# A change to a kernel

A Trainium2 kernel in Tile for eight cores. Each change is traced through the code before it is run; then its result is given, and at the end why.

## The inputs

From the reference program:

~~~python
D_MODEL = 2048
BATCH = 1
SEQ = 256
DEPTH = 2
CTX_LEN = 256
GRID_W = 64
W_A = 1024
HEAD_DIM = 64
N_HEADS = W_A // HEAD_DIM
W_B = 1024
POOL_WINDOWS = (2, 4, 8, 16)
N_POOL_GROUPS = len(POOL_WINDOWS)
POOL_GROUP_W = W_B // N_POOL_GROUPS
R_DECAY = 64
R_ICLR = 64
R_VRES = 32
NORM_EPS = 1e-6
GN_EPS = HEAD_DIM * 1e-5
OFF_RKV = 0
OFF_POOL = OFF_RKV + 3 * W_A
OFF_GATE_A = OFF_POOL + W_B
OFF_GATE_B = OFF_GATE_A + W_A
OFF_DECAY = OFF_GATE_B + W_B
OFF_ICLR = OFF_DECAY + 2 * R_DECAY
OFF_MERGE = OFF_ICLR + 2 * R_ICLR
IN_WIDTH = OFF_MERGE + 2 * D_MODEL
kernel_name = 'hybrid_bi_rwkv7_multipool_prefix_dit'
~~~

The reference program's inputs, by name, type and shape, before any split over the cores:

~~~text
x: bfloat16 [1, 256, 2048]
c: bfloat16 [1, 2048]
ctx: bfloat16 [1, 256, 2048]
c_ctx: bfloat16 [2048]
ada_w: bfloat16 [2, 2048, 6144]
ada_b: bfloat16 [2, 6144]
norm_g: bfloat16 [2, 2048]
w_in: bfloat16 [2, 2048, 10496]
tok_mu: bfloat16 [2, 3, 1024]
decay_w0: bfloat16 [2, 2, 1024]
decay_lora_b: bfloat16 [2, 2, 64, 1024]
iclr_a0: bfloat16 [2, 2, 1024]
iclr_lora_b: bfloat16 [2, 2, 64, 1024]
key_k: bfloat16 [2, 1024]
key_a: bfloat16 [2, 2, 1024]
bonus_rk: bfloat16 [2, 2, 16, 64]
gn_w: bfloat16 [2, 1024]
gn_b: bfloat16 [2, 1024]
vres_v0: bfloat16 [1, 1024]
vres_lora_a: bfloat16 [1, 2048, 32]
vres_lora_b: bfloat16 [1, 32, 1024]
pool_w: bfloat16 [2, 4, 256, 256]
pool_scale: bfloat16 [2, 1024]
w_out_a: bfloat16 [2, 1024, 2048]
w_out_b: bfloat16 [2, 1024, 2048]
w_out: bfloat16 [2, 2048, 2048]
final_g: bfloat16 [2048]
~~~

## The kernel

This version passes the check below.

~~~python
import math
from itertools import chain
import ml_dtypes
import numpy as np
import concourse.bass as bass
import concourse.tile as tile
from concourse import mybir
from concourse.kernels.custom_comms.mesh import tile_mesh_allgather_device
F32 = mybir.dt.float32
BF = mybir.dt.bfloat16
I32 = mybir.dt.int32
ALU = mybir.AluOpType
ACT = mybir.ActivationFunctionType
RG = [list(range(8))]
CSIG = math.exp(-0.5)
OFF_RKV, OFF_POOL, OFF_GA, OFF_GB, OFF_DEC, OFF_ICLR, OFF_MRG = 0, 3072, 4096, 5120, 6144, 6272, 6400
ALL8 = ("core_a", "core_b", "hbm")
CTX, LAT = 0, 1
def input_shard_spec():
    return {
        "ada_b": (None, None),
        "norm_g": (None, ALL8),
        "tok_mu": (None, None, ALL8),
        "decay_w0": (None, None, ALL8),
        "decay_lora_b": (None, None, None, ALL8),
        "iclr_a0": (None, None, ALL8),
        "iclr_lora_b": (None, None, None, ALL8),
        "key_k": (None, ALL8),
        "key_a": (None, None, ALL8),
        "bonus_rk": (None, None, ALL8, None),
        "gn_w": (None, ALL8),
        "gn_b": (None, ALL8),
        "vres_v0": (None, ALL8),
        "vres_lora_b": (None, None, ALL8),
        "pool_w": (None, ("core_a", "core_b"), None, "hbm"),
        "pool_scale": (None, ALL8),
        "w_out_a": (None, None, ALL8),
        "w_out_b": (None, None, ALL8),
        "w_out": (None, None, ALL8),
        "final_g": (ALL8,),
    }
def _tables():
    p = np.arange(128)[:, None] % 64
    f = np.arange(64)[None, :]
    eye = (p == f).astype(np.float32)
    m = [2.0 * (f < p), 2.0 * (f > p), f >= p, f <= p]
    for s in (1, 2, 4, 8, 16, 32):
        m.append(eye - 1.0 * ((p // (2 * s) == f // (2 * s)) & (p // s != f // s)))
    m.append(eye)
    masks = np.concatenate([np.asarray(a, np.float32) for a in m], axis=1)
    ident = np.eye(128, dtype=np.float32)
    blk = np.kron(np.eye(2), np.ones((64, 64))).astype(np.float32)
    ones = np.ones((128, 128), np.float32)
    blk2 = np.kron(np.eye(2), np.ones((64, 1))).astype(np.float32)
    cb = np.concatenate([masks, ident, blk, ones, blk2], axis=1).astype(ml_dtypes.bfloat16)
    pm = np.zeros((8, 256, 256), np.float32)
    for c in range(8):
        win = (2, 4, 8, 16)[c // 2]
        left = win // 2
        for t in range(256):
            lo, hi = max(t - left, 0), min(t + win - left, 256)
            pm[c, lo:hi, t] += 1.0 / (hi - lo)
            pm[c, t, t] -= 1.0
    pm = pm.reshape(8, 2, 128, 256).transpose(0, 2, 1, 3)
    return cb, np.ascontiguousarray(pm).astype(ml_dtypes.bfloat16)
def kernel(tc: tile.TileContext, ins: dict, outs: list) -> None:
    nc = tc.nc
    V, S, G, T = nc.vector, nc.scalar, nc.gpsimd, nc.tensor
    out = outs[0]
    pid = nc.sync.partition_id()
    vpid = nc.vector.partition_id()
    q4 = vpid // 2
    off_lat = nc.vector.snap(67 + (2 * (q4 % 2) - 1 - 65 * (q4 // 2) + 130 * (q4 // 3)))
    off_ctx = nc.vector.snap(1 + (2 * (vpid // 4) - 1))
    cbn, pmn = _tables()
    d_cb = nc.inline_tensor(cbn, name="tab_cb")
    d_pm = nc.inline_tensor(pmn, name="tab_pm")
    from contextlib import ExitStack
    es = ExitStack()
    with es:
        cp = es.enter_context(tc.sbuf_pool(name="const", bufs=1))
        wp = es.enter_context(tc.sbuf_pool(name="wts", bufs=1))
        xp = es.enter_context(tc.sbuf_pool(name="xn", bufs=1))
        sp = es.enter_context(tc.sbuf_pool(name="work", bufs=1))
        pmm = es.enter_context(tc.psum_pool(name="pmm", bufs=2))
        psc = es.enter_context(tc.psum_pool(name="psc", bufs=3))
        def tl(name, shape=(128, 256), dt=F32, tag=None, pool=None, bufs=None):
            kw = {} if bufs is None else {"bufs": bufs}
            return (pool or sp).tile(list(shape), dt, name=name, tag=tag or name, **kw)
        def ps1(name, shape, dt=F32):
            return psc.tile(list(shape), dt, name=name, tag="ps")
        def ps2(name, shape):
            return psc.tile(list(shape), F32, name=name, tag="ps2", bufs=1)
        def load(dst, src, eng=None):
            (eng or nc.sync).dma_start(out=dst, in_=src)
        cb = cp.tile([128, 11 * 64 + 386], BF, name="cb")
        load(cb[:, 704:1090], d_cb[:, 704:1090], nc.scalar)
        tdum = cp.tile([1, 2], F32, name="tdum")
        V.memset(tdum[:], 0.0)
        S.activation(tdum[:], tdum[:], ACT.Tanh)
        mk = [cb[:, 64 * i:64 * i + 64] for i in range(11)]
        Ls, Us, Ui, Li = mk[:4]
        lev = dict(zip((1, 2, 4, 8, 16, 32), mk[4:10]))
        id64 = mk[10]
        ident, blk, ones, blk2 = cb[:, 704:832], cb[:, 832:960], cb[:, 960:1088], cb[:, 1088:1090]
        hld = []
        for st in range(2):
            src = (ins["ctx"], ins["x"])[st]
            xo = tl(f"xo{st}", (128, 2, 256), BF)
            load(xo[:], src[0, :, bass.ds(pid * 256, 256)].rearrange("(t p) c -> p t c", p=128))
            hld.append(xo)
        ct = cp.tile([32, 128], BF, name="ct")
        load(ct[0:16, :], ins["c_ctx"].rearrange("(k p) -> k p", p=128))
        load(ct[16:32, :], ins["c"].rearrange("b (k p) -> (b k) p", p=128))
        adaw = {}
        def load_ada(l, js, gate=None):
            for j in js:
                w = wp.tile([128, 16, 256], BF, name="w8", tag="w8", bufs=5)
                if gate is not None:
                    V.tensor_copy(w[0:1, 0, 0:1], gate)
                load(w[:], ins["ada_w"][l, :, bass.ds(pid * 256 + j * 2048, 256)].rearrange("(k p) c -> p k c", p=128))
                adaw[l, j] = w
        load_ada(0, (1, 0))
        vts = [cp.tile([128, 128], BF, name=f"vt{i}") for i in range(2)]
        for i in range(2):
            V.memset(vts[i][:], 0.0)
        rows, nrow = {}, [0, 64]
        def vrow(name, n, src, i=1, eng=nc.gpsimd):
            load(vts[i][nrow[i] - 64 * i:nrow[i] - 64 * i + n, :], src, eng)
            rows[name] = nrow[i]
            nrow[i] += n
        for l in range(2):
            av = ins["ada_b"][l:l + 1, :].rearrange("l (j r q p) -> r (l j) q p", j=3, r=8, q=2, p=128)
            vrow(f"ab{l}", 6, av[bass.ds(pid, 1)].rearrange("o j q p -> (o j) q p"), 0, nc.sync)
        vrow("ng", 4, ins["norm_g"].rearrange("l (k p) -> (l k) p", p=128), 0, nc.scalar)
        vrow("w0", 4, ins["decay_w0"].rearrange("l j c -> (l j) c"))
        vrow("a0", 4, ins["iclr_a0"].rearrange("l j c -> (l j) c"))
        vrow("mu", 6, ins["tok_mu"].rearrange("l j c -> (l j) c"))
        vrow("kk", 2, ins["key_k"][:, :])
        vrow("ka", 4, ins["key_a"].rearrange("l j c -> (l j) c"))
        vrow("rk", 4, ins["bonus_rk"].rearrange("l j h c -> (l j) (h c)"))
        vrow("gw", 2, ins["gn_w"][:, :])
        vrow("gb", 2, ins["gn_b"][:, :])
        vrow("v0", 1, ins["vres_v0"][:, :])
        vrow("ps", 2, ins["pool_scale"][:, :])
        vrow("fg", 2, ins["final_g"].rearrange("(k p) -> k p", p=128))
        W = {}
        def load_w(l, name, src, n, gate=None):
            w = wp.tile([128, 16, n], BF, name=f"w{n}", tag="w8" if n == 256 else "w4", bufs=5 if n == 256 else 6)
            if gate is not None:
                V.tensor_copy(w[0:1, 0, 0:1], gate)
            load(w[:], src.rearrange("(k p) c -> p k c", p=128))
            W[l, name] = w
        lora = {}
        def load_lora(l):
            lw = tl("lorw", (128, 2, 128), BF, tag=f"lorw{l}")
            load(lw[:, 0, :], ins["decay_lora_b"][l].rearrange("d r c -> (d r) c"), nc.scalar)
            load(lw[:, 1, :], ins["iclr_lora_b"][l].rearrange("d r c -> (d r) c"), nc.scalar)
            lora[l] = lw
        def load_vl():
            wl = wp.tile([128, 16, 32], BF, name="wl", tag="wl", bufs=1)
            load(wl[:], ins["vres_lora_a"][0].rearrange("(k p) c -> p k c", p=128))
            lb = cp.tile([32, 128], BF, name="vlb")
            load(lb[:], ins["vres_lora_b"][0], nc.scalar)
            W[1, "vl"], W[1, "vlb"] = wl, lb
        def load_in(l, names, gate=None):
            wi = ins["w_in"]
            for nm in names:
                if nm == "dec":
                    load_w(l, nm, wi[l, :, OFF_DEC:OFF_DEC + 256], 256, gate)
                elif nm == "pool":
                    load_w(l, nm, wi[l, :, bass.ds((pid // 2) * 256 + OFF_POOL, 256)], 256, gate)
                    pw = tl("pwt", (128, 2, 128), BF, tag=f"pwt{l}")
                    load(pw[:], ins["pool_w"][l, 0].rearrange("(q p) o -> p q o", p=128), nc.scalar)
                    W[l, "pw"] = pw
                elif nm in ("m0", "m1"):
                    load_w(l, nm, wi[l, :, bass.ds(pid * 256 + (OFF_MRG + 2048 * int(nm[1])), 256)], 256, gate)
                else:
                    o = {"k": 1024, "v": 2048, "r": 0, "gb": OFF_GB, "ga": OFF_GA}[nm]
                    load_w(l, nm, wi[l, :, bass.ds(pid * 128 + o, 128)], 128, gate)
        def load_out(l, gate=None):
            woa = wp.tile([128, 2, 8, 256], BF, name="woa", tag="woa", bufs=1)
            wof = wp.tile([128, 16, 256], BF, name="wof", tag="wof", bufs=1)
            if gate is not None:
                V.tensor_copy(woa[0:1, 0, 0, 0:1], gate)
                V.tensor_copy(wof[0:1, 0, 0:1], gate)
            load(woa[:, 1], ins["w_out_b"][l].rearrange("(k p) c -> p k c", p=128))
            load(woa[:, 0], ins["w_out_a"][l].rearrange("(k p) c -> p k c", p=128))
            load(wof[:], ins["w_out"][l].rearrange("(k p) c -> p k c", p=128))
            W[l, "oa"], W[l, "of"] = woa, wof
        pmt = cp.tile([128, 2, 256], BF, name="pmt")
        h = []
        for st in range(2):
            hh = cp.tile([128, 2, 256], F32, name=f"h{st}")
            ph = ps1("ph", (128, 2, 2, 128), BF)
            for q in range(2):
                for t in range(2):
                    T.transpose(ph[:, q, t, :], hld[st][:, t, 128 * q:128 * q + 128], ident)
            V.tensor_copy(hh[:], ph[:].rearrange("p q t c -> p q (t c)"))
            h.append(hh)
        def sumsq(st, name):
            sqh = tl(f"sqh{st}", (128, 2, 256), BF, tag=f"gp_{st}")
            S.activation(sqh[:], h[st][:], ACT.Square)
            pq = pmm.tile([128, 2], F32, name="pssq", tag="po", bufs=1)
            for t in range(2):
                for q in range(2):
                    T.matmul(pq[:, t:t + 1], sqh[:, q, 128 * t:128 * t + 128], ones[:, 0:1], start=q == 0, stop=q == 1)
            return pq
        RT = 2048.0 ** 0.5
        vT = cp.tile([128, 128], F32, name="vT")
        vH = cp.tile([128, 128], F32, name="vH")
        omv = cp.tile([128, 128], F32, name="omv")
        omh = cp.tile([128, 128], F32, name="omh")
        v8 = cp.tile([128, 128], F32, name="v8")
        def vec_part(i):
            sl = slice(64 * i, 64 * i + 64)
            pt = ps1("pt", (128, 1024), BF)
            T.transpose(pt[:, 0:128], vts[i][:], ident)
            V.tensor_copy(vT[:, sl], pt[:, 0:64])
            if i:
                V.tensor_scalar(vH[:, sl], vT[:, sl], 0.5, None, ALU.mult)
                V.tensor_scalar(v8[:, sl], vT[:, sl], 8.0, None, ALU.mult)
                V.tensor_scalar(omv[:, sl], vT[:, sl], -1.0, 1.0, ALU.mult, ALU.add)
                V.tensor_scalar(omh[:, sl], vH[:, sl], -1.0, 1.0, ALU.mult, ALU.add)
        idf = cp.tile([128, 128], F32, name="idf")
        V.tensor_copy(idf[:], ident)
        smask = cp.tile([128, 256], F32, name="smask")
        V.memset(smask[:], 1.0)
        V.memset(smask[:].rearrange("p (c t) -> p c t", t=64)[:, :, 0:1], 0.0)
        pad = [[cp.tile([128, 464 if st else 260], F32, name=f"pad{st}{j}") for j in range(2)] for st in range(2)]
        def vc(name, i=0, src=None):
            src = vT if src is None else src
            return src[:, rows[name] + i:rows[name] + i + 1]
        mod = {}
        def ada(l, js):
            ps = pmm.tile([128, 2 * len(js), 4], F32, name="adaps", tag="po", bufs=1)
            for ji, j in enumerate(js):
                for q in range(2):
                    for kt in range(16):
                        T.matmul(ps[:, 2 * ji + q, :], adaw[l, j][:, kt, 128 * q:128 * q + 128], scT[:, kt, :],
                                 start=kt == 0, stop=kt == 15)
            for ji, j in enumerate(js):
                a = cp.tile([128, 2, 2], F32, name=f"ada{l}{j}")
                b = rows[f"ab{l}"] + 2 * j
                V.tensor_copy(a[:], ps[:, 2 * ji:2 * ji + 2, 0:2])
                V.tensor_tensor(a[:], a[:], ps[:, 2 * ji:2 * ji + 2, 2:4], ALU.add)
                V.tensor_tensor(a[:], a[:], vT[:, b:b + 2].unsqueeze(2).to_broadcast([128, 2, 2]), ALU.add)
                if j == 1:
                    g = rows["ng"] + 2 * l
                    V.tensor_scalar(a[:], a[:], 1.0, RT, ALU.add, ALU.mult)
                    V.tensor_tensor(a[:], a[:], vT[:, g:g + 2].unsqueeze(2).to_broadcast([128, 2, 2]), ALU.mult)
                if j == 2:
                    V.tensor_scalar(a[:], a[:], 0.25, None, ALU.mult)
                mod[l, j] = a
        def rsqrt(y, x, n, nm):
            i1 = tl("nwi" + nm, (128, 4), I32)
            V.tensor_scalar(i1[:, 0:n], x.bitcast(I32), 1, None, ALU.arith_shift_right)
            V.tensor_scalar(y.bitcast(I32), i1[:, 0:n], -1.0, float(0x5F1FFFF9), ALU.mult, ALU.add)
            t = tl("nwt" + nm, (128, 4))
            for a, b in ((0.703952253, 2.38924456), (0.5, 3.0)):
                V.tensor_tensor(t[:, 0:n], y, y, ALU.mult)
                V.scalar_tensor_tensor(t[:, 0:n], t[:, 0:n], -a, x, ALU.mult, ALU.mult)
                V.scalar_tensor_tensor(y, t[:, 0:n], a * b, y, ALU.add, ALU.mult)
        def rstd_of(allv, name, n=2):
            s4 = tl("s4" + name, (128, 4))
            V.tensor_reduce(s4[:, 0:n], allv.rearrange("p r t -> p t r"), mybir.AxisListType.X, ALU.add)
            y = tl("rst" + name, (128, 4))
            V.tensor_scalar(s4[:, 0:n], s4[:, 0:n], 2048e-6, None, ALU.add)
            rsqrt(y[:, 0:n], s4[:, 0:n], n, name)
            return y
        xg = {}
        def norm_apply(l, st, y):
            pr = pmm.tile([128, 256], F32, name="pr", tag="po", bufs=1)
            for t in range(2):
                T.matmul(pr[:, 128 * t:128 * t + 128], y[:, t:t + 1].to_broadcast([128, 128]), idf[:], start=True, stop=True)
            xo = tl(f"xo{st}", (128, 2, 256), BF)
            tmp = tl(f"xm{st}", (128, 2, 256), tag=f"sg_{st}")
            for q in range(2):
                V.tensor_tensor(tmp[:, q, :], h[st][:, q, :], pr[:], ALU.mult)
                S.activation(xo[:, q, :], tmp[:, q, :], ACT.Identity, scale=mod[l, 1][:, q, st:st + 1],
                             bias=mod[l, 0][:, q, st:st + 1])
            return xo
        def xg_tile(l, st):
            xg[l, st] = xp.tile([128, 8, 2, 256], BF, name=f"xg{st}", tag=f"xg{st}")
            return xg[l, st][:].rearrange("p r q t -> p r (q t)")
        def norm_send(l, st):
            yield 0, 0.6
            pq = sumsq(st, "n")
            yield 0.1, 5.0
            pay = tl(f"ssp{st}", (128, 2))
            V.tensor_copy(pay[:], pq[:])
            alls = tl(f"ssa{st}", (128, 8, 2))
            tile_mesh_allgather_device(tc, alls[:], pay[:], "R p f -> S p R f", replica_groups=RG)
            xo = norm_apply(l, st, rstd_of(alls[:], f"n{st}"))
            tile_mesh_allgather_device(tc, xg_tile(l, st), xo[:].rearrange("p q t -> p (q t)"),
                                       "R p f -> S p R f", replica_groups=RG)
            yield 0.9, 7.0
        def stats_both():
            pay = tl("sspb", (128, 4))
            for st in range(2):
                V.tensor_copy(pay[:, 2 * st:2 * st + 2], sumsq(st, "n")[:])
            alls = tl("ssab", (128, 8, 4))
            tile_mesh_allgather_device(tc, alls[:], pay[:], "R p f -> S p R f", replica_groups=RG)
            return pay, alls
        def norm_send_both(l, alls):
            y = rstd_of(alls[:], "nb", 4)
            xo = [norm_apply(l, st, y[:, 2 * st:2 * st + 2])[:].rearrange("p q t -> p (q t)") for st in range(2)]
            xa = [xg_tile(l, st) for st in range(2)]
            with tc.collective(replica_groups=RG, shared_outs=xa, sems=2) as cc:
                for st in range(2):
                    cc.remote_dma_broadcast_einops(xa[st], xo[st], remote_sem=cc.sems[st], repeat="R p f -> S p R f")
                for st in range(2):
                    cc.wait_inc(cc.sems[st], 16, acquire=[xa[st]])
        def mm(l, st, w, o=0, m=128):
            x = xg[l, st]
            ps = pmm.tile([128, 512], F32, name="mm", tag="mm")
            for kt in range(16):
                T.matmul(ps[0:m, 0:256], w[:, kt, o:o + m], x[:, kt // 2, kt % 2, :], start=kt == 0, stop=kt == 15)
            return ps[0:m, 0:256]
        def bcast_heads(rn, nm):
            rb = tl("rbh" + nm, (128, 4, 64))
            V.tensor_copy(rb[:], rn.unsqueeze(2).to_broadcast([128, 4, 64]))
            p = ps1("pbh", (128, 256))
            for t in range(2):
                T.matmul(p[:, 128 * t:128 * t + 128], rb[:, 2 * t:2 * t + 2, :].rearrange("p h c -> p (h c)"), idf[:],
                         start=True, stop=True)
            return p
        def head_sums(sq):
            p = ps1("phs", (128, 4))
            for t in range(2):
                T.matmul(p[:, 2 * t:2 * t + 2], sq[:, 128 * t:128 * t + 128], blk2, start=True, stop=True)
            return p
        vfirst = [cp.tile([128, 256], F32, name=f"vfirst{st}") for st in range(2)]
        S0 = [None, None]
        done = set()
        st_ = {}
        def c64(a):
            return a.rearrange("p (c t) -> p c t", t=64)
        def shifted(l, st, j, name, dt):
            z = f"_{st}"
            p = mm(l, st, W[l, name])
            pd = pad[st][j % 2]
            o = tl(name + z, dt=dt)
            bs = tl("shb" + z)
            if st == CTX:
                cen, sh, ov, bv, pv = pd[:, 1:257], pd[:, bass.ds(off_ctx, 256)], o[:], bs[:], p
            else:
                cen = pd[:, 67:67 + 264].rearrange("p (r w) -> p r w", w=66)[:, :, 0:64]
                sh = pd[:, bass.ds(off_lat, 264)].rearrange("p (r w) -> p r w", w=66)[:, :, 0:64]
                ov, bv, pv = c64(o[:]), c64(bs[:]), c64(p)
            S.copy(cen, pv)
            S.mul(bs[:], p, vc("mu", 3 * l + j, omv))
            V.scalar_tensor_tensor(ov, sh, vc("mu", 3 * l + j), bv, ALU.mult, ALU.add)
            return o
        def branch_a(l, st):
            emit = l == 0 or st == LAT
            z = f"_{st}"
            lw = lora[l]
            k = shifted(l, st, 1, "k", F32)
            k2 = tl("k2" + z, dt=BF)
            S.activation(k2[:], k[:], ACT.Square, scale=vc("kk", l))
            kb = tl("kb" + z, dt=BF)
            S.copy(kb[:], k[:])
            yield 2.1, 0
            dl = tl("dl" + z, dt=BF)
            S.activation(dl[:], mm(l, st, W[l, "dec"], 0), ACT.Tanh)
            yield 2.1, 0
            pa = mm(l, st, W[l, "dec"], 128)
            al = tl("al" + z, (128, 2, 256), BF)
            S.copy(al[:, 0, :], pa)
            V.tensor_tensor(al[:, 1, :], pa, al[:, 0, :], ALU.subtract)
            yield 2.1, 0
            n2 = tl("n2" + z, (128, 4))
            V.tensor_scalar(n2[:], head_sums(k2)[:], 1e-24, None, ALU.max)
            rn = tl("rn" + z, (128, 4))
            rsqrt(rn[:], n2[:], 4, "k" + z)
            vcn = l == 1
            if vcn:
                vl = tl("vl" + z, (32, 256), BF, tag="vl")
                S.copy(vl[:], mm(l, st, W[1, "vl"], 0, 32))
                yield 2.1, 0
            sg = tl("sg" + z, (128, 2, 256))
            tha = tl("tha" + z, (128, 2, 256), BF)
            cs = tl("cs" + z, (128, 2, 256))
            v = shifted(l, st, 2, "v", F32)
            yield 2.2, 0
            for d in range(2):
                dp = slice(64 * d, 64 * d + 64)
                pz = ps1("pz", (128, 512))
                T.matmul(pz[:, 0:256], lw[dp, 0, :], dl[dp, :], start=True, stop=True)
                for i in range(2):
                    T.matmul(pz[:, 256:512], lw[dp, 1, :], al[dp, i, :], start=i == 0, stop=i == 1)
                S.activation(sg[:, d, :], pz[:, 0:256], ACT.Tanh, scale=0.5, bias=vc("w0", 2 * l + d, vH))
                S.activation(tha[:, d, :], pz[:, 256:512], ACT.Tanh, scale=0.5, bias=vc("a0", 2 * l + d, vH))
            V.tensor_scalar(sg[:], sg[:], 1.0, None, ALU.add)
            V.tensor_tensor_scan(cs[:, 0, :], smask[:], sg[:, 0, :], 0.0, ALU.mult, ALU.add)
            V.tensor_tensor_scan(cs[:, 1, ::-1], smask[:], sg[:, 1, ::-1], 0.0, ALU.mult, ALU.add)
            kk = tl("kk" + z, dt=BF)
            pb = bcast_heads(rn[:], z)
            V.scalar_tensor_tensor(kk[:], k[:], vc("kk", l, vH), pb[:], ALU.mult, ALU.mult)
            gi = tl("gi" + z, (128, 2, 256), BF)
            S.activation(gi[:], cs[:], ACT.Exp, scale=0.5 * CSIG)
            gp = tl("gp" + z, (128, 2, 4, 66), BF)
            V.memset(gp[:, 0, :, 0:1], 1.0)
            V.memset(gp[:, 1, :, 64:65], 1.0)
            ge = tl("ge" + z, (128, 2, 2, 2))
            gv, gpv = [], []
            for d in range(2):
                cv_ = cs[:, d, :].rearrange("p (c t) -> p c t", t=64)
                S.activation(gp[:, d, :, 1 - d:65 - d], cv_, ACT.Exp, scale=-0.5 * CSIG)
                S.activation(ge[:, :, d, :], cv_[:, :, 63 if d == 0 else 0].rearrange("p (t s) -> p s t", s=2),
                             ACT.Exp, scale=-0.5 * CSIG)
                gv.append(gp[:, d, :, 1 - d:65 - d])
                gpv.append(gp[:, d, :, d:64 + d])
            yield 1.6, 0
            def bc2(a):
                return a[:].unsqueeze(1).to_broadcast([128, 2, 256])
            b_ = tl("b_" + z, (128, 2, 256), BF)
            V.tensor_scalar(b_[:], tha[:], 1.0, None, ALU.add)
            V.tensor_tensor(b_[:], b_[:], bc2(kk), ALU.mult)
            Xc = tl("Xc" + z, (128, 2, 256), BF)
            for d in range(2):
                V.tensor_tensor(c64(Xc[:, d, :]), c64(kk[:]), gpv[d], ALU.mult)
            Bc = tl("Bc" + z, (128, 2, 256), BF)
            V.tensor_tensor(Bc[:], b_[:], gi[:], ALU.mult)
            kd = tl("kd" + z, (128, 2, 256), BF)
            for d in range(2):
                V.tensor_scalar(kd[:, d, :], tha[:, d, :], vc("ka", 2 * l + d, vH), vc("ka", 2 * l + d, omh), ALU.mult, ALU.add)
            V.tensor_tensor(kd[:], kd[:], bc2(kb), ALU.mult)
            Kc = tl("Kc" + z, (128, 2, 256), BF)
            V.tensor_tensor(Kc[:], kd[:], gi[:], ALU.mult)
            if vcn:
                pz = ps1("pvz", (128, 256))
                T.matmul(pz[:], W[1, "vlb"][:], vl[:], start=True, stop=True)
                vg = tl("vg" + z, tag="Q" + z)
                S.activation(vg[:], pz[:], ACT.Tanh, scale=0.5, bias=vc("v0", 0, vH))
                dv = tl("dv" + z, tag="MTI" + z)
                V.tensor_tensor(dv[:], vfirst[st][:], v[:], ALU.subtract)
                V.scalar_tensor_tensor(dv[:], vg[:], 1.0, dv[:], ALU.add, ALU.mult)
                V.scalar_tensor_tensor(v[:], dv[:], 0.5, v[:], ALU.mult, ALU.add)
            else:
                S.copy(vfirst[st][:], v[:])
            vb = tl("vb" + z, dt=BF)
            S.copy(vb[:], v[:])
            Rc = r = None
            if emit:
                r = shifted(l, st, 0, "r", BF)
                yield 2.2, 0 if not vcn else 0.5
                Rc = tl("Rc" + z, (128, 2, 256), BF)
                for d in range(2):
                    V.tensor_tensor(c64(Rc[:, d, :]), c64(r[:]), gv[d], ALU.mult)
            else:
                yield 0.1, 2.0
            pv = ps1("pv", (128, 256))
            T.matmul(pv[:], blk, vb[:], start=True, stop=True)
            V.scalar_tensor_tensor(vb[:], pv[:], -1.0 / 64, v[:], ALU.mult, ALU.add)
            st_[l, st] = dict(Xc=Xc, Bc=Bc, Kc=Kc, Rc=Rc, vb=vb, v=v, r=r, kd=kd, ge=ge, emit=emit)
            yield 0.3, 1.0
        def blocks():
            for t in range(2):
                for h_ in range(2):
                    for s in range(2):
                        yield t, h_, s
        def hs(a, h_, c):
            return a[64 * h_:64 * h_ + 64, 64 * c:64 * c + 64]
        def chunk_scan(l, st):
            D = st_[l, st]
            emit, z = D["emit"], f"_{st}"
            Xc, Bc, Kc, Rc = D["Xc"], D["Bc"], D["Kc"], D["Rc"]
            def P(s):
                return slice(64 * s, 64 * s + 64)
            gua = tl("gua" + z, (128, 2560), BF)
            bkn = tl("bkn" + z, (128, 1024), F32)
            def gram(types, name):
                pg = ps2("pg", (128, 2, 4, 2, 64))
                o0 = {"GL": 0, "GU": 768, "AR": 1536}[name]
                o = gua[:, o0:o0 + 256 * len(types)].rearrange("p (h a t j) -> p h a t j", h=2, t=2, j=64)
                for i, (lt, rt, d, _) in enumerate(types):
                    for t, h_, s in blocks():
                        T.matmul(pg[P(s), h_, i, t, :], hs(lt[:, d, :], h_, 2 * t + s), hs(rt[:, d, :], h_, 2 * t + s),
                                 start=True, stop=True)
                i = 0
                while i < len(types):
                    n = i
                    while n < len(types) and types[n][3] is types[i][3]:
                        n += 1
                    V.tensor_tensor(o[:, :, i:n].rearrange("p h a t j -> p h (a t) j"),
                                    pg[:, :, i:n].rearrange("p h a t j -> p h (a t) j"),
                                    types[i][3].unsqueeze(1).unsqueeze(1).to_broadcast([128, 2, 2 * (n - i), 64]), ALU.mult)
                    i = n
                return o
            GL = gram([(Xc, Bc, 0, Ls), (Bc, Xc, 1, Ls), (Kc, Xc, 1, Ls)], "GL")
            yield 1.2, 0.7
            GU = gram([(Bc, Xc, 0, Us), (Xc, Bc, 1, Us), (Kc, Xc, 0, Us)], "GU")
            AkT = [GU[:, :, 2], GL[:, :, 2]]
            for g in (GL, GU):
                V.tensor_tensor(g[:, :, 0:2].rearrange("p h a t j -> p h (a t) j"),
                                g[:, :, 0:2].rearrange("p h a t j -> p h (a t) j"),
                                id64.unsqueeze(1).unsqueeze(1).to_broadcast([128, 2, 4, 64]), ALU.add)
            M = [GL[:, :, 0], GU[:, :, 1]]
            MT = [GU[:, :, 0], GL[:, :, 1]]
            yield 1.2, 0.0
            Vt = tl("Vt" + z, (128, 2, 2, 64), BF)
            pq = ps1("pq", (128, 8, 128), BF)
            for t in range(2):
                T.transpose(pq[:, t, :], D["vb"][:, 128 * t:128 * t + 128], ident)
            for d in range(2):
                for t in range(2):
                    T.transpose(pq[:, 2 + 2 * d + t, :], Xc[:, d, 128 * t:128 * t + 128], ident)
            S.copy(Vt[:], pq[:, 0:2].rearrange("p t (h c) -> p t h c", h=2))
            XP = tl("XP" + z, (128, 2, 2, 2, 128), BF, tag="sg" + z)
            for d in range(2):
                S.mul(XP[:, d, :, :, 0:64], pq[:, 2 + 2 * d:4 + 2 * d].rearrange("p t (h c) -> p h t c", h=2), 2.0)
            BK = bkn[:, 0:512].bitcast(BF).rearrange("p (a d t h c) -> p a d t h c", a=2, d=2, t=2, h=2)
            pq2 = ps1("pq2", (128, 8, 128), BF)
            for i, a in enumerate((Bc, Kc)):
                for d in range(2):
                    for t in range(2):
                        T.transpose(pq2[:, 4 * i + 2 * d + t, :], a[:, d, 128 * t:128 * t + 128], ident)
            S.copy(bkn[:, 0:512].bitcast(BF), pq2[:].rearrange("p a c -> p (a c)"))
            yield 0.8, 0.7
            pP = ps1("pP", (128, 2, 2, 2, 64))
            for d in range(2):
                for t, h_, s in blocks():
                    T.matmul(pP[P(s), d, h_, t, :], AkT[d][P(s), h_, t, :], Vt[P(s), t, h_, :], start=True, stop=True)
            S.copy(XP[:].rearrange("p d h t c -> p (d h t) c")[:, :, 64:128], pP[:].rearrange("p d h t c -> p (d h t) c"))
            def b4(m):
                return m.unsqueeze(1).unsqueeze(1).to_broadcast([128, 2, 2, 64])
            X, XT = [], []
            for d in range(2):
                a = tl(f"X{d}" + z, (128, 2, 2, 64), BF)
                b = tl(f"XT{d}" + z, (128, 2, 2, 64), BF)
                V.tensor_tensor(a[:], M[d], b4(lev[1]), ALU.mult)
                V.tensor_tensor(b[:], MT[d], b4(lev[1]), ALU.mult)
                X.append(a), XT.append(b)
            yield 0.6, 0.2
            if emit:
                AR = gram([(Bc, Rc, 0, Ui), (Kc, Rc, 0, Ui), (Bc, Rc, 1, Li), (Kc, Rc, 1, Li)], "AR")
                yield 1.4, 0.0
            for sz in (2, 4, 8, 16, 32):
                t1s = []
                for d in range(2):
                    p1 = ps1("p1", (128, 2, 2, 64))
                    for t, h_, s in blocks():
                        T.matmul(p1[P(s), h_, t, :], MT[d][P(s), h_, t, :], X[d][P(s), h_, t, :], start=True, stop=True)
                    t1 = tl(f"t1{d}" + z, (128, 2, 2, 64), BF)
                    V.tensor_tensor(t1[:], p1[:], b4(lev[sz]), ALU.mult)
                    t1s.append(t1)
                yield 0.75, 0.5
                for d in range(2):
                    t1 = t1s[d]
                    p2 = ps1("p2", (128, 2, 2, 2, 64))
                    for t, h_, s in blocks():
                        T.matmul(p2[P(s), 0, h_, t, :], t1[P(s), h_, t, :], XT[d][P(s), h_, t, :], start=True, stop=True)
                    if sz != 32:
                        for t, h_, s in blocks():
                            T.matmul(p2[P(s), 1, h_, t, :], XT[d][P(s), h_, t, :], t1[P(s), h_, t, :], start=True, stop=True)
                        S.copy(X[d][:], p2[:, 1])
                    S.copy(XT[d][:], p2[:, 0])
                yield 1.2 if sz != 32 else 0.75, 0.7
            WU = tl("WU" + z, (128, 2, 2, 2, 128), BF, tag="cs" + z)
            for d in range(2):
                pw = ps1("pw", (128, 2, 2, 128))
                for t, h_, s in blocks():
                    T.matmul(pw[P(s), h_, t, :], XT[d][P(s), h_, t, :], XP[P(s), d, h_, t, :], start=True, stop=True)
                S.mul(WU[:, d], pw[:], -1.0)
            yield 0.75, 0.8
            pT = ps2("pT", (128, 2, 2, 2, 2, 64))
            for d in range(2):
                for t, h_, s in blocks():
                    T.matmul(pT[P(h_), s, 0, d, t, :], WU[P(s), d, h_, t, 0:64], BK[P(s), 0, d, t, h_, :], start=True, stop=True)
                for t, h_, s in blocks():
                    o = pT[P(h_), s, 1, d, t, :]
                    T.matmul(o, BK[P(s), 1, d, t, h_, :], Vt[P(s), t, h_, :], start=True, stop=False)
                    T.matmul(o, BK[P(s), 0, d, t, h_, :], WU[P(s), d, h_, t, 64:128], start=False, stop=True)
            mti = tl("MTI" + z, (128, 2, 2, 2, 64), BF)
            def m4(a):
                return a.rearrange("p s d t c -> p s (d t) c")
            V.tensor_tensor(m4(mti[:]), m4(pT[:, :, 0]), id64.unsqueeze(1).unsqueeze(1).to_broadcast([128, 2, 4, 64]), ALU.add)
            n0 = bkn[:, 512:1024].rearrange("p (s d t c) -> p s d t c", s=2, d=2, t=2)
            V.tensor_tensor(m4(n0), m4(pT[:, :, 1]),
                            D["ge"][:].rearrange("p s d t -> p s (d t)").unsqueeze(3).to_broadcast([128, 2, 4, 64]), ALU.mult)
            order = [[0, 1, 2, 3], [3, 2, 1, 0]]
            if st == CTX:
                S0[CTX] = tl("S0_0", (128, 2, 4, 64), BF)
                S0[LAT] = tl("S0_1", (128, 2, 4, 64), BF)
                for d in range(2):
                    V.memset(S0[CTX][:, d, order[d][0], :], 0.0)
            for i in range(4 if st == CTX else 3):
                yield (1.2, 1.0) if i == 0 else (0.2, 0.6)
                if i == 0 and st == LAT:
                    yield "need", ("state", l)
                for d in range(2):
                    c = order[d][i]
                    t, s = c // 2, c % 2
                    dst = S0[st][:, d, order[d][i + 1], :] if i < 3 else S0[LAT][:, d, order[d][0], :]
                    if st == CTX and i == 0:
                        V.tensor_copy(dst, n0[:, s, d, t, :])
                        continue
                    pS = ps1("pS", (128, 64))
                    for h_ in range(2):
                        T.matmul(pS[P(h_), :], mti[P(h_), s, d, t, :], S0[st][P(h_), d, c, :], start=True, stop=True)
                    V.scalar_tensor_tensor(dst, pS[:], D["ge"][:, s, d, t:t + 1], n0[:, s, d, t, :], ALU.mult, ALU.add)
            if st == CTX:
                done.add(("state", l))
            if not emit:
                return
            yield 0.2, 0.3
            pQ = ps2("pQ", (128, 2, 2, 2, 2, 64))
            for d in range(2):
                for t, h_, s in blocks():
                    T.matmul(pQ[P(h_), s, 0, d, t, :], WU[P(s), d, h_, t, 0:64], AR[P(s), h_, 2 * d, t, :], start=True, stop=True)
            Q = tl("Q" + z, (128, 2, 2, 2, 64), BF)
            V.tensor_tensor(m4(Q[:]), m4(pQ[:, :, 0]),
                            Rc[:].rearrange("p d (t s j) -> p s (d t) j", s=2, j=64), ALU.add)
            yield 0.5, 0.5
            pY = ps2("pY", (128, 2, 4, 2, 64))
            for t, h_, s in blocks():
                o = pY[P(h_), s, 0, t, :]
                for d in range(2):
                    T.matmul(o, Vt[P(s), t, h_, :], AR[P(s), h_, 2 * d + 1, t, :], start=d == 0, stop=False)
                    T.matmul(o, WU[P(s), d, h_, t, 64:128], AR[P(s), h_, 2 * d, t, :], start=False, stop=d == 1)
            yield 0.6, 0.1
            pY2 = ps1("pY2", (128, 256))
            for t, h_, s in blocks():
                c = 2 * t + s
                for d in range(2):
                    T.matmul(hs(pY2, h_, c), S0[st][P(h_), d, c, :], Q[P(h_), s, d, t, :], start=d == 0, stop=d == 1)
            y = tl("y" + z)
            S.copy(y[:], pY2[:])
            yv = y[:].rearrange("p (t s j) -> p s t j", s=2, j=64)
            V.tensor_tensor(yv, pY[:, :, 0], yv, ALU.add)
            D["y"] = y
            yield 0.5, 1.4
        def gate(l, st, name, val, dst):
            z = f"_{st}"
            pg = mm(l, st, W[l, name])
            th = tl("gth" + z, tag=dst + z)
            S.activation(th[:], pg, ACT.Tanh, scale=0.5)
            V.scalar_tensor_tensor(th[:], th[:], 1.0, pg, ALU.add, ALU.mult)
            return th
        def pool_branch(l, st):
            z = f"_{st}"
            up = tl("up" + z, (128, 2, 256), BF, tag="tha" + z)
            for t in range(2):
                pp = pmm.tile([128, 512], F32, name="pp", tag="mm")
                for kt in range(16):
                    T.matmul(pp[:, 0:256], xg[l, st][:, kt // 2, kt % 2, 128 * t:128 * t + 128], W[l, "pool"][:, kt, :],
                             start=kt == 0, stop=kt == 15)
                S.copy(up[:, t, :], pp[:, 0:256])
                yield 2.1, 0.6 * t
            pld = tl("pld" + z, (128, 2, 256), BF, tag="gi" + z)
            pp = pmm.tile([128, 512], F32, name="pp2", tag="mm")
            for q in range(2):
                for j in range(2):
                    T.matmul(pp[:, 256 * q:256 * q + 256], up[:, j, 128 * q:128 * q + 128], pmt[:, j, :],
                             start=j == 0, stop=j == 1)
            S.copy(pld[:].rearrange("p q t -> p (q t)"), pp[:])
            yield 0.6, 0.8
            pp = pmm.tile([128, 512], F32, name="pp3", tag="mm")
            for q in range(2):
                T.matmul(pp[:, 0:256], W[l, "pw"][:, q, :], pld[:, q, :], start=q == 0, stop=q == 1)
            mx = tl("mx" + z, tag="b_" + z)
            S.mul(mx[:], pp[:, 0:256], vc("ps", l))
            yield 0.3, 0
            th = gate(l, st, "gb", None, "gp")
            gb = tl("gbm" + z, dt=BF, tag="k2" + z)
            V.tensor_tensor(gb[:], th[:], mx[:], ALU.mult)
            allb = tl("allb" + z, (128, 8, 256), BF, tag="allb")
            tile_mesh_allgather_device(tc, allb[:], gb[:], "R p f -> S p R f", replica_groups=RG)
            st_[l, st]["allb"] = allb
            yield 2.1, 4.0
        def gate_a(l, st):
            st_[l, st]["thg"] = gate(l, st, "ga", None, "al")
            yield 2.1, 0.8
        def merge_gates(l, st):
            z = f"_{st}"
            thm = tl("thm" + z, (128, 4, 256), BF)
            for m in range(2):
                for q in range(2):
                    S.activation(thm[:, 2 * m + q, :], mm(l, st, W[l, f"m{m}"], 128 * q), ACT.Tanh, scale=0.5)
                    yield 2.1, 0
            st_[l, st]["thm"] = thm
        def bonus(l, st):
            D, z = st_[l, st], f"_{st}"
            kd, r, v, thg = D["kd"], D["r"], D["v"], D["thg"]
            bq = tl("bq" + z, tag="Xc" + z)
            V.tensor_scalar(bq[:], kd[:, 0, :], vc("rk", 2 * l), None, ALU.mult)
            V.scalar_tensor_tensor(bq[:], kd[:, 1, :], vc("rk", 2 * l + 1), bq[:], ALU.mult, ALU.add)
            V.tensor_tensor(bq[:], bq[:], r[:], ALU.mult)
            bqb = tl("bqb" + z, (128, 2, 256), BF, tag="k" + z)
            S.copy(bqb[:, 0, :], bq[:])
            V.tensor_tensor(bqb[:, 1, :], bq[:], bqb[:, 0, :], ALU.subtract)
            yield 0, 2.0
            pb = ps1("pb", (128, 256))
            for i in range(2):
                T.matmul(pb[:], blk, bqb[:, i, :], start=i == 0, stop=i == 1)
            V.tensor_tensor(bq[:], pb[:], v[:], ALU.mult)
            V.scalar_tensor_tensor(bq[:], bq[:], vc("gb", l), thg[:], ALU.add, ALU.mult)
            tgw = tl("tgw" + z, tag="b_" + z)
            S.mul(tgw[:], thg[:], vc("gw", l, v8))
            D["bq"], D["tgw"] = bq, tgw
            yield 0.3, 0
        def group_norm(l, st):
            D, z = st_[l, st], f"_{st}"
            y = D["y"]
            y2 = tl("y2" + z, dt=BF, tag="kb" + z)
            S.activation(y2[:], y[:], ACT.Square)
            yield 0, 0.8
            V.tensor_tensor(y[:], y[:], D["tgw"][:], ALU.mult)
            va = tl("va" + z, (128, 4))
            V.tensor_scalar(va[:], head_sums(y2)[:], 64 * 64e-5, None, ALU.add)
            yield 0.1, 2.4
            rv = tl("rv" + z, (128, 4))
            rsqrt(rv[:], va[:], 4, "g" + z)
            pbh = bcast_heads(rv[:], z)
            yield 0.6, 0
            V.tensor_tensor(y[:], y[:], pbh[:], ALU.mult)
            ga = tl("gam" + z, dt=BF, tag="dl" + z)
            V.tensor_tensor(ga[:], y[:], D["bq"][:], ALU.add)
            alla = tl("alla" + z, (128, 8, 256), BF, tag="bkn" + z)
            tile_mesh_allgather_device(tc, alla[:], ga[:], "R p f -> S p R f", replica_groups=RG)
            D["alla"] = alla
            yield 0, 5.0
        def out_proj(l, st):
            D, z = st_[l, st], f"_{st}"
            woa, thm = W[l, "oa"], D["thm"]
            mg = tl("mg" + z, (128, 2, 256), BF, tag="MTI" + z)
            mbs = []
            for q in range(2):
                pp = pmm.tile([128, 512], F32, name="pab", tag="po", bufs=1)
                for kt in range(8):
                    T.matmul(pp[:, 0:256], woa[:, 1, kt, 128 * q:128 * q + 128], D["allb"][:, kt, :], start=kt == 0, stop=kt == 7)
                mb = tl(f"mb{q}" + z, tag=("k", "shb")[q] + z)
                V.scalar_tensor_tensor(mb[:], thm[:, 2 + q, :], 1.0, pp[:, 0:256], ALU.add, ALU.mult)
                mbs.append(mb)
                yield 1.05, 0.5
            for q in range(2):
                pp = pmm.tile([128, 512], F32, name="paa", tag="po", bufs=1)
                for kt in range(8):
                    T.matmul(pp[:, 0:256], woa[:, 0, kt, 128 * q:128 * q + 128], D["alla"][:, kt, :], start=kt == 0, stop=kt == 7)
                ma = tl("ma" + z, tag="y" + z)
                V.scalar_tensor_tensor(ma[:], thm[:, q, :], 1.0, pp[:, 0:256], ALU.add, ALU.mult)
                V.tensor_tensor(mg[:, q, :], ma[:], mbs[q][:], ALU.add)
                yield 1.05, 0.5 if q == 0 else 6.0
            allm = xp.tile([128, 8, 2, 256], BF, name="allm", tag=f"xg{st}")
            tile_mesh_allgather_device(tc, allm[:].rearrange("p r q t -> p r (q t)"), mg[:].rearrange("p q t -> p (q t)"),
                                       "R p f -> S p R f", replica_groups=RG)
            for q in range(2):
                pp = pmm.tile([128, 512], F32, name="po", tag="po", bufs=1)
                for kt in range(16):
                    T.matmul(pp[:, 0:256], W[l, "of"][:, kt, 128 * q:128 * q + 128], allm[:, kt // 2, kt % 2, :],
                             start=kt == 0, stop=kt == 15)
                V.scalar_tensor_tensor(h[st][:, q, :], pp[:, 0:256], mod[l, 2][:, q, st:st + 1], h[st][:, q, :],
                                       ALU.mult, ALU.add)
                yield 2.1, 0.5
        def need(*keys):
            for k in keys:
                yield "need", k
        def flag(key):
            done.add(key)
            yield 0, 0
        def act(f):
            f()
            yield 0, 0
        def schedule(*threads):
            live = [[g, 0.0, None] for g in threads]
            clock = 0.0
            while live:
                for t in live:
                    if t[2] in done:
                        t[2] = None
                can = [t for t in live if t[2] is None]
                assert can, [t[2] for t in live]
                now = [t for t in can if t[1] <= clock]
                t = now[0] if now else min(can, key=lambda t: t[1])
                try:
                    cost, lat = next(t[0])
                except StopIteration:
                    live.remove(t)
                    continue
                if cost == "need":
                    t[2] = lat
                    continue
                clock = max(clock, t[1]) + cost
                t[1] = clock + lat
        def warm(src, n):
            p = pmm.tile([128, 512], F32, name="warm", tag="mm")
            for _ in range(n):
                T.matmul(p[:, 0:256], ones, src, start=True, stop=True)
        pay, alls = stats_both()
        cth = cp.tile([32, 128], F32, name="cth")
        S.activation(cth[:], ct[:], ACT.Tanh, scale=0.5)
        V.scalar_tensor_tensor(cth[:], cth[:], 1.0, ct[:], ALU.add, ALU.mult)
        chl = cp.tile([32, 2, 128], BF, name="chl")
        V.tensor_scalar(cth[:], cth[:], 0.5, None, ALU.mult)
        V.tensor_copy(chl[:, 0, :], cth[:])
        V.tensor_tensor(chl[:, 1, :], cth[:], chl[:, 0, :], ALU.subtract)
        pt2 = ps1("pt2", (128, 1024), BF)
        for i in range(2):
            T.transpose(pt2[:, 32 * i:32 * i + 32], chl[:, i, :], ident[0:32, 0:32])
        scT = cp.tile([128, 16, 4], BF, name="scT")
        V.tensor_copy(scT[:].rearrange("p k s -> p s k"), pt2[:, 0:64].rearrange("p (s k) -> p s k", k=16))
        vec_part(0)
        load_in(0, ("dec", "k"), pay[0:1, 0:1])
        load(cb[:, 0:704], d_cb[:, 0:704], nc.scalar)
        load_lora(0)
        ada(0, (1, 0))
        norm_send_both(0, alls)
        for st in range(2):
            for j in range(2):
                G.memset(pad[st][j][:], 0.0)
        vec_part(1)
        gc, gl = xg[0, CTX][0:1, 0, 0, 0:1], xg[0, LAT][0:1, 0, 0, 0:1]
        load_in(0, ("v", "r"), gc)
        load_ada(0, (2,), gl)
        load_in(0, ("ga", "pool", "gb", "m0", "m1"), gl)
        load(pmt[:], d_pm[bass.ds(pid, 1)].rearrange("o p j t -> (o p) j t"))
        load_out(0, gl)
        def lz(f, *a):
            yield from f(*a)
        def do(f, *a):
            return act(lambda: f(*a))
        def tail(l, st, *extra):
            return chain(lz(gate_a, l, st), lz(bonus, l, st), lz(group_norm, l, st), *extra, need(("merge", l, st)),
                         lz(out_proj, l, st), flag(("out", l, st)))
        def side(l, st):
            return chain(lz(pool_branch, l, st), lz(merge_gates, l, st), flag(("merge", l, st)))
        with tc.manual_schedule(engines={mybir.EngineType.PE, mybir.EngineType.Pool}):
            schedule(
                chain(lz(branch_a, 0, CTX), flag("a0c"), lz(chunk_scan, 0, CTX),
                      tail(0, CTX, need("a0l"), do(ada, 1, (1, 0)), do(load_in, 1, ("dec", "pool"))),
                      lz(norm_send, 1, CTX), lz(branch_a, 1, CTX), lz(chunk_scan, 1, CTX)),
                chain(need("a0c"), lz(branch_a, 0, LAT), do(load_ada, 1, (1,)), do(load_lora, 1), do(load_vl),
                      do(load_in, 1, ("k", "v", "r", "gb")), do(ada, 0, (2,)), do(load_ada, 1, (0,)), flag("a0l"),
                      need(("merge", 0, CTX)), lz(chunk_scan, 0, LAT),
                      tail(0, LAT, do(load_in, 1, ("ga",)), need(("merge", 0, LAT)), do(load_in, 1, ("m0", "m1")),
                           do(load_ada, 1, (2,))),
                      do(load_out, 1), lz(norm_send, 1, LAT), lz(branch_a, 1, LAT), flag("a1l"),
                      lz(chunk_scan, 1, LAT), tail(1, LAT, do(ada, 1, (2,)))),
                chain(need("a0l"), lz(side, 0, CTX), lz(side, 0, LAT), need("a1l"), lz(side, 1, LAT)),
            )
        st = LAT
        pq = sumsq(st, "f")
        pay = tl("sspf", (128, 2))
        V.tensor_copy(pay[:], pq[:])
        hg = tl("hg", (128, 2, 256), BF, tag="xo1")
        for q in range(2):
            V.tensor_scalar(hg[:, q, :], h[st][:, q, :], vc("fg", q), RT, ALU.mult, ALU.mult)
        alls = tl("ssaf", (128, 8, 2))
        fin = tl("fin", (128, 2, 256), BF, tag="gp_0")
        finall = xp.tile([128, 2, 8, 256], BF, name="finall", tag="xg0")
        pf = ps1("pf", (128, 2, 2, 128), BF)
        for t in range(2):
            for q in range(2):
                T.transpose(pf[:, t, q, :], hg[:, q, 128 * t:128 * t + 128], ident)
            S.copy(fin[:, t, :], pf[:, t].rearrange("p q c -> p (q c)"))
        with tc.collective(replica_groups=RG, shared_outs=[alls[:], finall[:, 0], finall[:, 1]], sems=3) as cc:
            for i, (o, m) in enumerate(((alls[:], pay[:]), (finall[:, 0], fin[:, 0, :]), (finall[:, 1], fin[:, 1, :]))):
                cc.remote_dma_broadcast_einops(o, m, remote_sem=cc.sems[i], repeat="R p f -> S p R f")
            for i, o in enumerate((alls[:], finall[:, 0], finall[:, 1])):
                cc.wait_inc(cc.sems[i], 16, acquire=[o])
        y = rstd_of(alls[:], "f", 2)
        for t in range(2):
            ot = tl("ot", (128, 8, 256), BF, tag=f"gua_{t}")
            V.tensor_scalar(ot[:], finall[:, t], y[:, t:t + 1], None, ALU.mult)
            load(out[0, 128 * t:128 * t + 128, :].rearrange("t (r c) -> t r c", r=8), ot[:], (nc.sync, nc.scalar)[t])
~~~

## The check

Each version is built for the chip and then run in the instruction-level simulator with its race detector on. The run must end, and the outputs must be finite and agree with the reference within bounds. A version can fail by a data race, a semaphore race, a deadlock, NaN or inf, wrong values, a read of memory that it has not written, or a refusal by the build. The simulator fills memory that was never written with NaN and refuses most reads of bytes that still belong to an earlier tile. Tile gives a tile its slot at its first write; tiles of one tag take their slots in the order in which the code first writes them, while other ready work may be reordered; a deadlock over slots is found when the kernel is built.

## Change 1, to the kernel above

~~~diff
--- before.py
+++ after.py
@@ -666,10 +666,13 @@
             th = gate(l, st, "gb", None, "gp")
             gb = tl("gbm" + z, dt=BF, tag="k2" + z)
             V.tensor_tensor(gb[:], th[:], mx[:], ALU.mult)
+            yield 2.1, 0.8
+            if (l, st) == (0, LAT):
+                yield "need", "outb"
             allb = tl("allb" + z, (128, 8, 256), BF, tag="allb")
             tile_mesh_allgather_device(tc, allb[:], gb[:], "R p f -> S p R f", replica_groups=RG)
             st_[l, st]["allb"] = allb
-            yield 2.1, 4.0
+            yield 0, 0
         def gate_a(l, st):
             st_[l, st]["thg"] = gate(l, st, "ga", None, "al")
             yield 2.1, 0.8
@@ -734,6 +737,8 @@
                 mb = tl(f"mb{q}" + z, tag=("k", "shb")[q] + z)
                 V.scalar_tensor_tensor(mb[:], thm[:, 2 + q, :], 1.0, pp[:, 0:256], ALU.add, ALU.mult)
                 mbs.append(mb)
+                if q == 1:
+                    done.add("outb")
                 yield 1.05, 0.5
             for q in range(2):
                 pp = pmm.tile([128, 512], F32, name="paa", tag="po", bufs=1)
@@ -822,10 +827,11 @@
         def do(f, *a):
             return act(lambda: f(*a))
         def tail(l, st, *extra):
-            return chain(lz(gate_a, l, st), lz(bonus, l, st), lz(group_norm, l, st), *extra, need(("merge", l, st)),
+            return chain(need(("bonus", l, st)), lz(group_norm, l, st), *extra, need(("merge", l, st)),
                          lz(out_proj, l, st), flag(("out", l, st)))
         def side(l, st):
-            return chain(lz(pool_branch, l, st), lz(merge_gates, l, st), flag(("merge", l, st)))
+            return chain(lz(gate_a, l, st), lz(bonus, l, st), flag(("bonus", l, st)), lz(pool_branch, l, st),
+                         lz(merge_gates, l, st), flag(("merge", l, st)))
         with tc.manual_schedule(engines={mybir.EngineType.PE, mybir.EngineType.Pool}):
             schedule(
                 chain(lz(branch_a, 0, CTX), flag("a0c"), lz(chunk_scan, 0, CTX),
~~~

### Trace

1. The hunks, in order.
 - `pool_branch`: after `gb` a new `yield 2.1, 0.8`; for (0, LAT) a wait on "outb"; then `allb` and its all-gather; the last yield becomes `0, 0`. Touches tags `k2`, `allb`.
 - `out_proj`: `done.add("outb")` after the second `mb`.
 - `tail`: `gate_a` and `bonus` go; `need(("bonus", l, st))` arrives before `group_norm`.
 - `side`: `gate_a`, `bonus` and the bonus flag now stand before `pool_branch`. Touches tags `al`, `Xc`, `k`, `b_` and PSUM tags `mm`, `ps`.

2. "outb": can the new wait starve? `out_proj(0, CTX)` needs ("merge", 0, CTX), which the side thread sets before `side(0, LAT)`, and ("bonus", 0, CTX), set earlier still. The key is therefore added without needing the LAT side. `allb` has one slot under tag "allb", and its CTX readers, the `woa[:, 1, ...]` matmuls, are emitted before `done.add("outb")`. This hunk closes.

3. Names: `bonus` reads `D["thg"]`, set by `gate_a` directly before it, and `kd`, `r`, `v`, set at the end of `branch_a`. `side(0, CTX)` starts after "a0l", `side(1, LAT)` after "a1l", and `side(0, LAT)` after `side(0, CTX)`. `group_norm` reads `tgw` and `bq` behind the bonus flag. All are written first.

4. Tag `Xc_1`: does `bq` take the slot while `chunk_scan(1, LAT)` still has PE reads of `Xc` to emit? Take clock 0 at flag "a1l", with the CTX thread assumed finished. Thread 2 precedes thread 3 in `now`.
 - GL: clock 1.2, thread 2 ready 1.9.
 - `gate_a`: clock 3.3, thread 3 ready 4.1.
 - GU: clock 4.5, ready 4.5.
 - Transposes of `Xc`, `Bc`, `Kc`: clock 5.3, ready 6.0.
 - `bonus` first part, `bq`: thread 3 ready 7.3.

 The last `Xc` read is emitted just before `bq`, so this one closes in that schedule.

5. Tag `b__1`: the pool `work` has `bufs=1`. Three tiles use it: `b_`, then `tgw = tl("tgw" + z, tag="b_" + z)`, then `mx = tl("mx" + z, tag="b_" + z)`. Formerly `bonus` followed the whole scan in its thread, with the pool branch running beside the scan. Now `tgw` always precedes `mx` in one thread. The reader of `tgw` is `V.tensor_tensor(y[:], y[:], D["tgw"][:], ALU.mult)` in `group_norm`, which needs `y`, the last product of `chunk_scan`. So `S.mul(mx[:], pp[:, 0:256], ...)` cannot write until the scan has ended. Does anything the scan needs stand behind `mx`?

6. PSUM tag `mm`: `pmm` has `bufs=2`. From the pool branch on, with slots A and B: `pp` t=0 A, `pp` t=1 B, `pp2` A, `pp3` B, the `gb` gate A, first merge gate B. `pp3` is released only when `S.mul` has read it into `mx`. The first merge-gate matmul therefore waits for `mx`, hence for `group_norm`, hence for `y`.

7. Is that matmul on PE ahead of scan matmuls? PE is in `manual_schedule`, so its order is emission order. Continuing from 5.3:
 - pP: 6.6; AR: 8.2; sz 2 first half: 8.95, ready 9.45.
 - `bonus` second part with `tgw`: 9.25, then the flag.
 - pool t=0: 11.35; sz 2 second half: 12.55, ready 13.25.
 - pool t=1: 14.65, ready 15.25; sz 4 first half: 15.4.
 - `pp2`: 16.0; sz 4 second half: 17.2, ready 17.9.
 - `pp3` and `mx`: 17.5; `gb` gate: 19.6, ready 20.4.
 - sz 8 first half: 20.35, ready 20.85.
 - `allb` gather at 20.4, cost 0; then `mm(1, LAT, m0)` at 20.4.

 The rest of sz 8, sz 16, sz 32, WU, pT, pQ and pY all come later on PE. The Trainium skill's TensorE page says matmuls start and complete in program order; only weight loads are pulled ahead. So PE stands at m0, which waits for B, `mx`, `tgw`, `y`, and later matmuls on the same PE. The circle is closed.

8. Could vector or scalar reordering free it? The cycle's fixed edges are one slot of `b__1`, two slots of `mm` and PE order; `y` truly depends on the later matmuls. No reordering of V or S gives `y` earlier. Layer 0 LAT has the same shape: after ("merge", 0, CTX) the scan and `side(0, LAT)` run together, and "outb" waits only on the CTX output, not on the LAT scan. Its exact interleaving was not run through.

9. Weighing: names, `allb` and `Xc_1` hold. The swapped order of `tgw` and `mx` in one slot, with PE held at the merge gate, is a slot cycle visible when the kernel is built, before any value is computed. The forecast is a deadlock.

Verdict before the run: it deadlocks (chance of passing: 5 in 100).

### Result

The version deadlocked.

~~~text
concourse.bass_interp.DeadlockException: Deadlock detected!
Tile S0_0_3410 (needed by I-3412, InstMemset from kernel.py::588) is waiting for a slot of tag 'S0_0' (without tag= or offset=, a tile's tag is its name) of pool 'work' (bufs=1); all of that tag's slots are held by S0_0_1415.
Tile bq_1_1695 (needed by I-1696, InstTensorScalarPtr from kernel.py::691) is waiting for a slot of tag 'Xc_1' of pool 'work' (bufs=1); all of that tag's slots are held by Xc_1_938.
Tile mx_0_1339 (needed by I-1340, InstActivation from kernel.py::664) is waiting for a slot of tag 'b__0' of pool 'work' (bufs=1); all of that tag's slots are held by tgw_0_1227.
Tile w256_1998 (needed by I-1999, InstDMACopy from kernel.py::95) is waiting for a slot of tag 'w8' of pool 'wts' (bufs=5); all of that tag's slots are held by w256_369, w256_377, w256_380, w8_1040, w8_1095.
Tile woa_3283 (needed by I-3285, InstDMACopy from kernel.py::95) is waiting for a slot of tag 'woa' (without tag= or offset=, a tile's tag is its name) of pool 'wts' (bufs=1); all of that tag's slots are held by woa_384.
Tile wof_3284 (needed by I-3287, InstDMACopy from kernel.py::95) is waiting for a slot of tag 'wof' (without tag= or offset=, a tile's tag is its name) of pool 'wts' (bufs=1); all of that tag's slots are held by wof_385.
Tile pg_1625 (needed by I-1626, InstMatmult from kernel.py::480) is waiting for a slot of tag 'ps2' of pool 'psc' (bufs=1); all of that tag's slots are held by pY_1592.
If the tiles on a line above must be live at the same time, raise bufs= for their tag or give some of them another tag.
Core 0, ins I-1362, InstTensorTensor from kernel.py::668 deadlocked waiting for instruction I-1340, InstActivation from kernel.py::664 to complete in instruction I-1362
Core 0, ins I-1424, InstRemoteDMABroadcastHostgenTriggerAnt from custom_comms/mesh.py::144 deadlocked waiting for instruction I-1362, InstTensorTensor from kernel.py::668 to complete in instruction I-1424
[cut]
~~~

## Trying a fix

Steps 5 to 7 found the `b_` cycle; the message shows it in layer 0 CTX: mx_0_1339 waits for the slot of tgw_0_1227, and S0_0_1415 precedes the send I-1424. The cut message also lists pg_1625 against pY_1592. Exactly 32 pY matmuls, 1593 to 1624, separate them, so this `gram` is the LAT scan's GU, emitted at `yield 0.6, 0.1`, before the CTX pY2. Yet pY is freed by the add into `yv`, which needs pY2, later on PE: a second cycle over the one `ps2` slot. A repair needs `mx` outside tgw's slot and no foreign `ps2` tile between pY and pY2. Tag `tha` has equal size, and its tenant `up` ends at pp2; joining both steps keeps PE order sound.

~~~diff
--- before.py
+++ after.py
@@ -621,5 +621,4 @@
                     T.matmul(o, Vt[P(s), t, h_, :], AR[P(s), h_, 2 * d + 1, t, :], start=d == 0, stop=False)
                     T.matmul(o, WU[P(s), d, h_, t, 64:128], AR[P(s), h_, 2 * d, t, :], start=False, stop=d == 1)
-            yield 0.6, 0.1
             pY2 = ps1("pY2", (128, 256))
             for t, h_, s in blocks():
@@ -632,5 +631,5 @@
             V.tensor_tensor(yv, pY[:, :, 0], yv, ALU.add)
             D["y"] = y
-            yield 0.5, 1.4
+            yield 1.1, 1.4
         def gate(l, st, name, val, dst):
             z = f"_{st}"
@@ -661,5 +660,5 @@
             for q in range(2):
                 T.matmul(pp[:, 0:256], W[l, "pw"][:, q, :], pld[:, q, :], start=q == 0, stop=q == 1)
-            mx = tl("mx" + z, tag="b_" + z)
+            mx = tl("mx" + z, tag="tha" + z)
             S.mul(mx[:], pp[:, 0:256], vc("ps", l))
             yield 0.3, 0
~~~

`mx` now waits only for the pp2 matmuls that read `up`, all earlier on PE, and pY's release no longer has another scan's matmuls before pY2. No space is added, since both tiles of `tha` take 1 KiB per partition. The risk is the shifted interleaving: on PE, the `pb` matmuls of `bonus`, which need `bq`, must still follow the last `Xc` transpose. Recounted for layer 0 LAT, the transposes end at 70.05 and `bq` follows at that clock, so a pass is likely. Chance of passing: 86 in 100.

The patched version passed the check.

The run confirms that the patched version builds and passes the simulator; it was not run on a chip. It cures the fault: joining `pY` and `pY2` is enough for the "ps2" cycle, at the price of the interleaving point between them. "found the `b_` cycle" is false: in layer 0 CTX, where the message shows it, that was a wait, without a cycle. So "A repair needs `mx` outside tgw's slot" does not follow from that wait. No run tested either half of the patch alone. `bq` in tag `Xc` still rests on the thread clock.

## Why change 1 failed

The cycle that decides the case is the one over "ps2", in layer 0, between the CTX and LAT scans. A tile of a one-slot tag must not be allocated on PE, whose order is emission order under `manual_schedule`, before the PE work that the present holder's release depends on. That rule comes from the code.

The change moved work between threads, so at `yield 0.6, 0.1` the LAT thread was ready while CTX lay 0.1 ahead of the clock. In the first kernel the same yield stood; only the thread clock kept `gram` out.

In layer 0 CTX the wait of `mx` on `tgw` closes no cycle. It ends when `group_norm` has read `tgw`, and in layer 0 CTX nothing on the way to `y` needs `mx`: with `pp3` holding one `mm` slot, the merge gates can use the other. The stuck `mx`, the product into `gb` and the send after it are likely victims. The `tha` tag removes that wait.

On a chip. The build stops while the instructions are being ordered, so no program exists and nothing reaches a chip.

The trace in hindsight. The forecast was right. The cause was wrong: step 7 decided it, in layer 1 LAT, while the message points to layer 0 CTX and tag "ps2".

Step 6, "The first merge-gate matmul therefore waits for `mx`", is false: `mm` has two slots, and the `gb` gate's slot is free once `th` is computed, with `pp3` still holding the other. Step 7, "So PE stands at m0", falls with it: `chunk_scan(0, LAT)` needs ("merge", 0, CTX), so CTX's merge gates precede I-1626, where PE stood; no `mm` tile is listed as waiting. Step 8's "fixed edges" lean on both.

Step 5's `tgw` before `mx` is real and appears in the message as a wait; the patched version has `mx` under `tha`. Step 8 left layer 0 unrun. Step 9's "with PE held at the merge gate" repeats the error of steps 6 and 7, and no step looked at tag "ps2".

To carry over. When a change moves work between cooperatively scheduled threads with a fixed PE order, check each yield between the write of a single-slot PSUM tile and its last read: another thread's allocation of that tag must not be emitted there if the last read depends on PE work emitted after the yield.
